# A change to a kernel

A Trainium2 kernel in Tile for eight cores. Each change is traced through the code before it is run; then its result is given, and at the end why.

## The inputs

From the reference program:

~~~python
D_MODEL = 1024
BATCH = 1
SEQ = 1024
DEPTH = 1
N_HEADS = 16
HEAD_DIM = 64
MIX_WIDTH = N_HEADS * HEAD_DIM
N_MIXERS = 2
SB_Q_BLOCK = 128
MOBA_BLOCK = 256
MOBA_TOPK = 3
MOBA_Q_CHUNK = 32
REL_BUCKETS = 32
REL_MAX_DIST = 128
LN_EPS = 1e-5
DEEPNORM_ALPHA = (2.0 * DEPTH) ** 0.25
DEEPNORM_BETA = (8.0 * DEPTH) ** -0.25
NEG_INF = -1e30
kernel_name = "hybrid_stickbreak_moba_deepnorm"
_drawn_inputs = setup_float32
def setup_float32(seed: int = 0) -> dict:
    key = jax.random.key(0)
    kx, kin, kout, kg, kb, kr = jax.random.split(key, 6)
    x = jax.random.normal(kx, (BATCH, SEQ, D_MODEL), jnp.float32)
    w_in = jax.random.normal(kin, (DEPTH, D_MODEL, 4 * MIX_WIDTH), jnp.float32) * D_MODEL ** -0.5
    w_out = (jax.random.normal(kout, (DEPTH, MIX_WIDTH, D_MODEL), jnp.float32)
             * MIX_WIDTH ** -0.5 * DEEPNORM_BETA)
    ln_g = 1.0 + 0.02 * jax.random.normal(kg, (DEPTH, D_MODEL), jnp.float32)
    ln_b = 0.02 * jax.random.normal(kb, (DEPTH, D_MODEL), jnp.float32)
    rel_table = 0.2 * jax.random.normal(kr, (REL_BUCKETS, N_HEADS), jnp.float32)
    return {"x": x, "w_in": w_in, "w_out": w_out, "ln_g": ln_g, "ln_b": ln_b,
            "rel_table": rel_table}
def setup_float32(seed=0):
    import zlib
    import numpy as np
    out = dict(_drawn_inputs(seed))
    spreads = {}
    factors = {}
    for name, (base, spread) in spreads.items():
        noise = np.random.default_rng([zlib.crc32(name.encode()), seed]).standard_normal(out[name].shape)
        drawn = base * np.exp(spread * noise) if base else spread * noise
        out[name] = __import__('jax').numpy.asarray(drawn.astype(out[name].dtype))
    for name, factor in factors.items():
        out[name] = (out[name] * factor).astype(out[name].dtype)
    return out
def setup_inputs():
    return {k: jnp.asarray(v).astype(jnp.bfloat16) for k, v in setup_float32(0).items()}
~~~

## The kernel

This version passes the check below.

~~~python
from contextlib import ExitStack
import concourse.bass as bass
import concourse.tile as tile
from concourse import mybir
from concourse.kernels.custom_comms.operand import DstId, remote_transfer
from concourse.libnrt import PhysicalAddress, logical_to_physical_core_id
from concourse.replica_groups import get_dma_mask_from_physical
F32 = mybir.dt.float32
BF = mybir.dt.bfloat16
AF = mybir.ActivationFunctionType
ALU = mybir.AluOpType
ET = mybir.EngineType
ALPHA = 2.0 ** 0.25
EPS = 1e-5
CORES = [list(range(8))]
GROUPS = [(256, 512), (0, 256), (768, 1024), (512, 768)]
def input_shard_spec():
    return {}
def kernel(tc, ins, outs):
    nc = tc.nc
    x, w_in, w_out = ins["x"], ins["w_in"], ins["w_out"]
    out = outs[0]
    PS = bass.MemoryType.PSUM
    NG = len(GROUPS)
    with ExitStack() as es:
        cp = es.enter_context(tc.tile_pool(name="const", bufs=1))
        wp = es.enter_context(tc.tile_pool(name="work", bufs=1))
        ep = es.enter_context(tc.tile_pool(name="wexp", bufs=4))
        pp = es.enter_context(tc.tile_pool(name="psum", bufs=1, space=PS))
        uid = [0]
        def bank(i, shape, dt, name):
            uid[0] += 1
            return pp.tile(shape, dt, name=f"{name}{uid[0]}", offset=2048 * i)
        es.enter_context(tc.manual_schedule(engines={ET.PE, ET.Activation, ET.Pool, ET.SP, ET.DVE}))
        ident = cp.tile([128, 128], BF, name="ident")
        negone = cp.tile([128, 128], BF, name="negone")
        negtri = cp.tile([128, 128], BF, name="negtri")
        ones1 = cp.tile([128, 128], BF, name="ones1")
        nhalf = cp.tile([128, 1], F32, name="nhalf")
        warm = cp.tile([128, 512], BF, name="warm")
        nc.vector.memset(warm[:], 0.0)
        nc.vector.memset(ones1[:], 1.0)
        nc.vector.memset(negone[:], -1.0)
        nc.vector.memset(nhalf[:], -0.5)
        nc.gpsimd.affine_select(out=ident[:], in_=ones1[:], pattern=[[1, 128]], base=0,
                                channel_multiplier=-1, compare_op=ALU.is_equal, fill=0.0)
        nc.gpsimd.affine_select(out=negtri[:], in_=negone[:], pattern=[[-1, 128]], base=0,
                                channel_multiplier=1, compare_op=ALU.is_ge, fill=0.0)
        big = cp.tile([128, 4, 128], BF, name="big")
        keep = cp.tile([128, 4, 128], BF, name="keep")
        nc.vector.memset(big[:], 1e30)
        nc.gpsimd.affine_select(out=keep[:], in_=big[:], pattern=[[0, 4], [1, 128]], base=0,
                                channel_multiplier=-1, compare_op=ALU.is_gt, fill=0.0)
        wps = bank(0, [128, 512], F32, "wps")
        for _ in range(5):
            nc.tensor.matmul(wps[:], lhsT=warm[:, :128], rhs=warm[:], start=True, stop=True)
        xs = wp.tile([128, 2, 1024], BF, name="xs")
        xo = wp.tile([96, 1024], BF, name="xo")
        w = wp.tile([128, 4, 8, 128], BF, name="w")
        wo = wp.tile([128, 8, 1024], BF, name="wo")
        wv = w_in[0].rearrange("(c p) (t e) -> t p c e", p=128, t=4)
        dma = nc.sync.dma_start
        for r in range(2):
            dma(out=xs[:, r, :], in_=x[0][128 * r:128 * r + 128])
        pid = nc.sync.partition_id()
        apid = nc.scalar.partition_id()
        for i, (eng, p) in enumerate(((nc.scalar, apid), (nc.scalar, apid), (nc.sync, pid))):
            eng.dma_start(out=xo[32 * i:32 * i + 32, :], in_=x[0][bass.ds(p * 32 + 256 * (i + 1), 32), :])
        def load_w(t):
            dma(out=w[:, t], in_=wv[t][:, :, bass.ds(pid * 128, 128)])
        load_w(0)
        load_w(1)
        split = []
        for a, b in GROUPS:
            rows = (b - a) // 8
            split.append((rows, 128 // rows))
        avg, tot = {}, {}
        for rows, nq in sorted(set(split)):
            m = cp.tile([128, 128], F32, name=f"avg{nq}")
            for q in range(nq):
                sl = m[:, rows * q:rows * (q + 1)]
                nc.vector.tensor_scalar(sl, ident[:, 0:rows], 1.0 / nq, None, ALU.mult)
                for k in range(1, nq):
                    nc.vector.scalar_tensor_tensor(sl, ident[:, rows * k:rows * (k + 1)], 1.0 / nq, sl,
                                                   ALU.mult, ALU.add)
            avg[nq] = m
            tot[nq] = cp.tile([128, 128], F32, name=f"tot{nq}")
            nc.vector.tensor_scalar(tot[nq][:], m[:], nq / 1024.0, None, ALU.mult)
        mine, ev, ob, og = [], [], [], []
        for (a, b), (rows, nq) in zip(GROUPS, split):
            mine.append(wp.tile([128, 8, rows], BF, name=f"mine{a}"))
            ev.append(wp.tile([128, 8, rows], BF, name=f"ev{a}"))
            ob.append(wp.tile([128, 1024 // nq], BF, name=f"ob{a}"))
            og.append(wp.tile([rows, 8, 1024], BF, name=f"og{a}"))
        mx = wp.tile([128, 96, 8], BF, name="mx")
        xg = [wp.tile([128, 256, 8], BF, name=f"xg{i}") for i in range(3)]
        cc = es.enter_context(tc.collective(replica_groups=CORES, sems=2 * NG + 3,
                                            shared_outs=[t[:] for t in ev + og + xg]))
        xT = [wp.tile([128, 4, 256], BF, name=f"xT{i}") for i in range(2)]
        qT = wp.tile([128, 1024], BF, name="qT")
        kT = wp.tile([128, 1024], BF, name="kT")
        gT = wp.tile([128, 1024], F32, name="gT")
        V = wp.tile([128, 8, 128], BF, name="V")
        nacc, nz = [0], [0]
        deferred = []
        def flush():
            for f in deferred:
                f()
            deferred.clear()
        def acc_tile(shape, name):
            nacc[0] += 1
            return bank(4 + nacc[0] % 2, shape, F32, name)
        def transpose_rb(r):
            cols = slice(128 * r, 128 * r + 128)
            for hf in range(2):
                pT = bank(4 + 2 * r + hf, [128, 4, 128], BF, "pT")
                for i in range(4):
                    dc = 4 * hf + i
                    nc.tensor.transpose(pT[:, i, :], xs[:, r, 128 * dc:128 * dc + 128], ident[:])
                (nc.vector.tensor_copy if hf == 0 else nc.scalar.copy)(xT[hf][:, :, cols], pT[:])
        def transpose_own():
            for hf in range(2):
                pT = bank(2 + hf, [128, 4, 96], BF, "pO")
                for i in range(4):
                    dc = 4 * hf + i
                    nc.tensor.transpose(pT[:, i, :], xo[:, 128 * dc:128 * dc + 128], ident[0:96, 0:96])
                (nc.vector.tensor_copy if hf == 0 else nc.scalar.copy)(
                    mx[:, :, 4 * hf:4 * hf + 4], pT[:].rearrange("p d r -> p r d"))
            incs = []
            for i in range(3):
                incs.append(cc.remote_dma_broadcast_einops(
                    xg[i][:].rearrange("p (r j) d -> p r (j d)", r=8),
                    mx[:, 32 * i:32 * i + 32, :].rearrange("p j d -> p (j d)"),
                    remote_sem=cc.sems[2 * NG + i], repeat="R p f -> S p R f"))
            for i in range(3):
                cc.wait_inc(cc.sems[2 * NG + i], incs[i], acquire=[xg[i][:]])
        def xcols(p, dc):
            return xT[dc // 4][:, dc % 4, :] if p == 0 else xg[p - 1][:, :, dc]
        def xblock(r, dc):
            p, o = r // 2, r % 2
            return xT[dc // 4][:, dc % 4, 128 * o:128 * o + 128] if p == 0 else xg[p - 1][:, 128 * o:128 * o + 128, dc]
        def proj_T(t, dst, scale, p):
            acc = acc_tile([128, 256], "acc")
            for dc in range(8):
                nc.tensor.matmul(acc[:], lhsT=w[:, t, dc, :], rhs=xcols(p, dc), start=dc == 0, stop=dc == 7)
            nc.vector.tensor_scalar(dst[:, 256 * p:256 * p + 256], acc[:], scale, None, ALU.mult)
            flush()
        def proj_V(p):
            acc = acc_tile([128, 2, 128], "accv")
            for i in range(2):
                for dc in range(8):
                    nc.tensor.matmul(acc[:, i, :], lhsT=xblock(2 * p + i, dc), rhs=w[:, 2, dc, :],
                                     start=dc == 0, stop=dc == 7)
            nc.vector.tensor_scalar(V[:, 2 * p:2 * p + 2, :], acc[:], 0.5, None, ALU.mult)
            flush()
        def proj_G(p):
            proj_T(3, gT, 1.0, p)
        def proj_QK(p):
            proj_T(0, qT, 0.125, p)
            proj_T(1, kT, 1.0, p)
        def span(c, kb):
            lo = max(128 * kb, 512 * c)
            return lo, 512 * (c + 1) - lo
        def qk(zt, kb, lo, n, stop):
            for h in range(2):
                nc.tensor.matmul(zt[:, h, :n], lhsT=kT[64 * h:64 * h + 64, 128 * kb:128 * kb + 128],
                                 rhs=qT[64 * h:64 * h + 64, lo:lo + n], start=True, stop=stop)
        sp, fold = {}, {}
        def softplus_steps(c, kbs):
            zts = []
            for kb in kbs:
                lo, n = span(c, kb)
                nz[0] += 1
                zt = bank(2 * (nz[0] % 2), [128, 2, 512], F32, "zs")
                qk(zt, kb, lo, n, True)
                zts.append(zt)
            for kb, zt in zip(kbs, zts):
                lo, n = span(c, kb)
                s = wp.tile([128, 2, n], BF, name=f"sp{c}_{kb}")
                nc.scalar.activation(s[:], zt[:, :, :n], AF.Softplus)
                if kb >= 4 * c:
                    nc.gpsimd.affine_select(out=s[:, :, 0:128], in_=s[:, :, 0:128], pattern=[[0, 2], [1, 128]],
                                            base=0, channel_multiplier=-1, compare_op=ALU.is_gt, fill=0.0)
                sp[c, kb] = s
                if kb > 0:
                    deferred.append(lambda kb=kb, s=s, n=n: fold_step(c, kb, s, n))
        def fold_step(c, kb, s, n):
            t = wp.tile([128, n], BF, name=f"fold{c}_{kb}")
            nc.vector.tensor_tensor(t[0:64, :], s[0:64, 0, :], s[64:128, 0, :], ALU.add)
            nc.vector.tensor_tensor(t[64:128, :], s[64:128, 1, :], s[0:64, 1, :], ALU.add)
            if kb < 4 * c + 3:
                prev = fold[c, kb]
                pn = prev.shape[1]
                nc.vector.tensor_tensor(t[:, n - pn:], t[:, n - pn:], prev[:], ALU.add)
            fold[c, kb - 1] = t
        transpose_rb(0)
        transpose_rb(1)
        transpose_own()
        proj_QK(0)
        nc.vector.tensor_copy(w[0:1, 2, 0, 0:1], qT[0:1, 0:1])
        load_w(2)
        load_w(3)
        dma(out=wo[:], in_=w_out[0].rearrange("(c p) f -> p c f", p=128))
        xres = []
        for a, b in GROUPS:
            rows = (b - a) // 8
            nq = 128 // rows
            xr = wp.tile([128, 1024 // nq], BF, name=f"xr{a}")
            for q in range(nq):
                dma(out=xr[rows * q:rows * (q + 1), :],
                    in_=x[0][bass.ds(pid * rows + a, rows), 1024 // nq * q:1024 // nq * (q + 1)])
            xres.append(xr)
        lngb = {}
        for rows, nq in sorted(set(split)):
            f = 1024 // nq
            lg = cp.tile([128, f], BF, name=f"lg{nq}")
            lb = cp.tile([128, f], BF, name=f"lb{nq}")
            for t, src in ((lg, ins["ln_g"]), (lb, ins["ln_b"])):
                for q in range(nq):
                    dma(out=t[rows * q:rows * (q + 1), :], in_=src[0:1, f * q:f * (q + 1)].broadcast_to([rows, f]))
            lngb[nq] = (lg, lb)
        proj_QK(1)
        proj_T(0, qT, 0.125, 2)
        softplus_steps(0, [3, 2])
        proj_T(1, kT, 1.0, 2)
        softplus_steps(0, [1, 0])
        proj_QK(3)
        proj_V(3)
        softplus_steps(1, [7, 6])
        proj_V(2)
        proj_V(1)
        softplus_steps(1, [5, 4])
        proj_G(3)
        proj_G(2)
        softplus_steps(1, [3, 2])
        proj_G(1)
        softplus_steps(1, [1])
        proj_G(0)
        softplus_steps(1, [0])
        proj_V(0)
        gate = wp.tile([128, 1024], F32, name="gate")
        th = wp.tile([128, 1024], F32, name="th")
        def make_tanh(a, b):
            nc.scalar.activation(th[:, a:b], gT[:, a:b], AF.Tanh, scale=0.5)
        def slots(g):
            return [(g, kb) for kb in range(GROUPS[g][1] // 128 - 2, -1, -2)]
        def geometry(g, k0):
            a, b = GROUPS[g]
            res, off = [], 0
            for kb in (k0, k0 + 1):
                lo = max(128 * kb, a)
                res.append((kb, lo, b - lo, off))
                off += b - lo
            return res, off
        ne = [0]
        def logits(batch):
            zs = []
            for g, k0 in batch:
                a, b = GROUPS[g]
                c = a // 512
                zt = bank(2 * (ne[0] % 3), [128, 2, 512], F32, "ze")
                ne[0] += 1
                zs.append(zt)
                geo, cols = geometry(g, k0)
                for kb, lo, n, off in geo:
                    for h in range(2):
                        hp = slice(64 * h, 64 * h + 64)
                        nc.tensor.matmul(zt[:, h, off:off + n], lhsT=kT[hp, 128 * kb:128 * kb + 128],
                                         rhs=qT[hp, lo:lo + n], start=off == 0, stop=False, skip_group_check=True)
                for kb, lo, n, off in geo:
                    clo = max(lo, 128 * (kb + 1))
                    if clo < b:
                        ft = fold[c, kb]
                        co = clo - (512 * (c + 1) - ft.shape[1])
                        for h in range(2):
                            hp = slice(64 * h, 64 * h + 64)
                            nc.tensor.matmul(zt[:, h, off + clo - lo:off + n], lhsT=negone[hp, :],
                                             rhs=ft[hp, co:co + b - clo], start=False, stop=False,
                                             skip_group_check=True)
            res = []
            for (g, k0), zt in zip(batch, zs):
                a, b = GROUPS[g]
                c = a // 512
                geo, cols = geometry(g, k0)
                for kb, lo, n, off in geo:
                    so = lo - span(c, kb)[0]
                    for h in range(2):
                        nc.tensor.matmul(zt[:, h, off:off + n], lhsT=negtri[:], rhs=sp[c, kb][:, h, so:so + n],
                                         start=False, stop=off > 0, skip_group_check=True)
                wt = ep.tile([128, 2, 512], BF, name="wt", tag="wt")
                nc.scalar.activation(wt[:, :, :cols], zt[:, :, :cols], AF.Exp)
                res.append((g, k0, wt))
            return res
        oaccs = {}
        def masks(items):
            for g, k0, wt in items:
                if k0 * 128 >= GROUPS[g][0]:
                    for _, _, _, off in geometry(g, k0)[0]:
                        nc.vector.tensor_tensor(wt[:, :, off:off + 128], wt[:, :, off:off + 128], keep[:, 0:2, :],
                                                ALU.min)
        def make_gate(a, b):
            nc.vector.scalar_tensor_tensor(gate[:, a:b], th[:, a:b], 1.0, gT[:, a:b], ALU.add, ALU.mult)
        def av(items):
            for g, k0, wt in items:
                a, b = GROUPS[g]
                if not oaccs:
                    oall = bank(6, [128, 2, 256], F32, "oacc")
                    for i in range(3):
                        oaccs[i] = oall[:, i % 2, :]
                if g not in oaccs:
                    oaccs[g] = bank(2, [128, 256], F32, "oacc")
                oacc = oaccs[g]
                geo, _ = geometry(g, k0)
                for kb, lo, n, off in reversed(geo):
                    first = kb == b // 128 - 1
                    pieces = [(0, 128), (128, n - 128)] if kb * 128 >= a and not first else [(0, n)]
                    for po, m in pieces:
                        o = lo - a + po
                        for h in range(2):
                            nc.tensor.matmul(oacc[64 * h:64 * h + 64, o:o + m], lhsT=V[:, kb, 64 * h:64 * h + 64],
                                             rhs=wt[:, h, off + po:off + po + m], start=first, stop=kb == 0,
                                             skip_group_check=True)
                if k0 == 0:
                    send_rows(g, oacc)
        def send_rows(g, oacc):
            a, b = GROUPS[g]
            nc.vector.tensor_tensor(mine[g][:].rearrange("p s f -> p (s f)"), oacc[:, :b - a],
                                    gate[:, a:b], ALU.mult)
            inc = cc.remote_dma_broadcast_einops(ev[g][:], mine[g][:], remote_sem=cc.sems[2 * g],
                                                 rearrange="R p S f -> S p R f")
            cc.wait_inc(cc.sems[2 * g], inc, acquire=[ev[g][:]])
        ys, hs, mvs, pms, rss = {}, {}, {}, {}, {}
        def out_proj(g, bk):
            rows, nq = split[g]
            f = 1024 // nq
            yb = bank(bk, [128, 512], F32, "y")
            y, pms[g] = yb[:, :f], yb[:, f:f + 2]
            for R in range(8):
                for q in range(nq):
                    nc.tensor.matmul(y[rows * q:rows * (q + 1), :], lhsT=ev[g][:, R, :],
                                     rhs=wo[:, R, f * q:f * (q + 1)], start=R == 0, stop=R == 7,
                                     tile_position=(0, rows * q))
            ys[g] = y
        def stats(g, on_act):
            a, b = GROUPS[g]
            rows, nq = split[g]
            f = 1024 // nq
            h = wp.tile([128, f], F32, name=f"h{a}")
            mv = cp.tile([128, 2], F32, name=f"mv{a}")
            if on_act:
                nc.vector.scalar_tensor_tensor(h[:], xres[g][:], ALPHA, ys[g], ALU.mult, ALU.add,
                                               accum_out=mv[:, 0:1])
                sq = wp.tile([128, f], F32, name=f"sq{a}")
                nc.scalar.activation(sq[:], h[:], AF.Square, accum_out=mv[:, 1:2])
            else:
                nc.vector.scalar_tensor_tensor(h[:], xres[g][:], ALPHA, ys[g], ALU.mult, ALU.add)
                st = cp.tile([128, 6], F32, name=f"st{a}")
                nc.vector.bn_stats(st[:], h[:])
                nc.vector.bn_aggr(mv[:], st[:])
                nc.vector.scalar_tensor_tensor(mv[:, 1:2], mv[:, 0:1], mv[:, 0:1], mv[:, 1:2], ALU.mult, ALU.add)
            hs[g], mvs[g] = h, (mv, (tot if on_act else avg)[nq])
        def row_moments(g):
            mv, m = mvs[g]
            nc.tensor.matmul(pms[g], lhsT=m[:], rhs=mv[:], start=True, stop=True)
        def scale(g):
            a, b = GROUPS[g]
            lg, lb = lngb[split[g][1]]
            h = hs[g]
            mu = cp.tile([128, 2], F32, name=f"mu{a}")
            nc.vector.tensor_copy(mu[:], pms[g])
            vv = cp.tile([128, 1], F32, name=f"vv{a}")
            nc.vector.scalar_tensor_tensor(vv[:], mu[:, 0:1], mu[:, 0:1], mu[:, 1:2], ALU.mult, ALU.subtract,
                                           reverse1=True)
            nc.vector.tensor_scalar(vv[:], vv[:], 0.0, EPS, ALU.max, ALU.add)
            rs = cp.tile([128, 1], F32, name=f"rs{a}")
            nc.gpsimd.tensor_tensor(rs[:], vv[:], nhalf[:], ALU.pow)
            nc.vector.scalar_tensor_tensor(h[:], h[:], mu[:, 0:1], lg[:], ALU.subtract, ALU.mult)
            rss[g] = rs
        def final_scale(g):
            lb = lngb[split[g][1]][1]
            nc.vector.scalar_tensor_tensor(ob[g][:], hs[g][:], rss[g][:], lb[:], ALU.mult, ALU.add)
        def part(mask, q, n):
            bits = [i for i in range(16) if mask >> i & 1]
            return sum(1 << i for i in bits[q::n])
        def rows_out(*gs):
            for arm in tc.SwitchCoreId([ET.Pool, ET.SP]):
                me = arm.logical % 8
                phys = [logical_to_physical_core_id(arm.logical - me + r, arm.node_id_4) for r in range(8)]
                cores = [get_dma_mask_from_physical(p, phys[0]) for p in phys]
                dst = PhysicalAddress.from_phys(phys[0], node_id=arm.node_id_4)
                for g in gs:
                    rows, nq = split[g]
                    f = 1024 // nq
                    cc.remote_dma_fused([
                        remote_transfer(dst_ids=[DstId(rid=dst.rid, pnc=dst.pnc)], dma_engine_mask=part(cores[me], q, nq),
                                        remote_sem=cc.sems[2 * g + 1].sem, src=ob[g][rows * q:rows * (q + 1), :],
                                        dst=og[g][:, me, f * q:f * (q + 1)])
                        for q in range(nq)])
                if me == 0:
                    for g in gs:
                        (a, b), (rows, nq) = GROUPS[g], split[g]
                        cc.wait_inc(cc.sems[2 * g + 1], sum(m.bit_count() for m in cores),
                                    acquire=[og[g][:]])
                        ov = out[0, a:b, :].rearrange("(r p) f -> p r f", p=rows)
                        dma(out=ov, in_=og[g][:])
        A, B, C, D = [slots(g) for g in range(4)]
        flush()
        make_tanh(0, 512)
        w0 = logits(A)
        masks(w0)
        w1 = logits([B[0], C[0]])
        make_gate(0, 512)
        av(w0)
        masks(w1)
        make_tanh(512, 1024)
        w2 = logits(C[1:3])
        av(w1[:1])
        out_proj(0, 7)
        av(w1[1:])
        stats(0, False)
        make_gate(512, 1024)
        w3 = logits([C[3], D[0]])
        row_moments(0)
        scale(0)
        av(w2)
        masks(w3)
        final_scale(0)
        w4 = logits(D[1:3])
        av(w3)
        out_proj(1, 7)
        av(w4[:1])
        stats(1, True)
        av(w4[1:])
        rows_out(0)
        out_proj(2, 3)
        stats(2, True)
        row_moments(1)
        scale(1)
        out_proj(3, 6)
        stats(3, True)
        final_scale(1)
        rows_out(1)
        row_moments(2)
        scale(2)
        row_moments(3)
        scale(3)
        final_scale(2)
        final_scale(3)
        rows_out(2, 3)
~~~

## The check

Each version is built for the chip and then run in the instruction-level simulator with its race detector on. The run must end, and the outputs must be finite and agree with the reference within bounds. A version can fail by a data race, a semaphore race, a deadlock, NaN or inf, wrong values, a read of memory that it has not written, or a refusal by the build. The simulator fills memory that was never written with NaN and refuses most reads of bytes that still belong to an earlier tile. Tile gives a tile its slot at its first write; tiles of one tag take their slots in the order in which the code first writes them, while other ready work may be reordered; a deadlock over slots is found when the kernel is built.

## Change 1, to the kernel above

~~~diff
--- before.py
+++ after.py
@@ -362,7 +362,7 @@
         def row_moments(g):
             mv, m = mvs[g]
             nc.tensor.matmul(pms[g], lhsT=m[:], rhs=mv[:], start=True, stop=True)
-        def scale(g):
+        def scale(g, between=None):
             a, b = GROUPS[g]
             lg, lb = lngb[split[g][1]]
             h = hs[g]
@@ -374,11 +374,13 @@
             nc.vector.tensor_scalar(vv[:], vv[:], 0.0, EPS, ALU.max, ALU.add)
             rs = cp.tile([128, 1], F32, name=f"rs{a}")
             nc.gpsimd.tensor_tensor(rs[:], vv[:], nhalf[:], ALU.pow)
+            if between is not None:
+                final_scale(between)
             nc.vector.scalar_tensor_tensor(h[:], h[:], mu[:, 0:1], lg[:], ALU.subtract, ALU.mult)
             rss[g] = rs
-        def final_scale(g):
+        def final_scale(g, eng=nc.vector):
             lb = lngb[split[g][1]][1]
-            nc.vector.scalar_tensor_tensor(ob[g][:], hs[g][:], rss[g][:], lb[:], ALU.mult, ALU.add)
+            eng.scalar_tensor_tensor(ob[g][:], hs[g][:], rss[g][:], lb[:], ALU.mult, ALU.add)
         def part(mask, q, n):
             bits = [i for i in range(16) if mask >> i & 1]
             return sum(1 << i for i in bits[q::n])
@@ -438,12 +440,11 @@
         scale(1)
         out_proj(3, 6)
         stats(3, True)
-        final_scale(1)
+        final_scale(1, nc.gpsimd)
         rows_out(1)
         row_moments(2)
         scale(2)
         row_moments(3)
-        scale(3)
-        final_scale(2)
+        scale(3, 2)
         final_scale(3)
         rows_out(2, 3)
~~~

### Trace

1. The hunks, in order.
 - `def scale(g, between=None)`: signature only.
 - Inside `scale`: an optional `final_scale(between)` after the Pool `pow` and before the in-place update of `h`. It touches `ob`, `hs`, `rss` and `lb` of group `between`.
 - `final_scale(g, eng=nc.vector)`: the engine becomes a parameter; the operands stay.
 - `final_scale(1, nc.gpsimd)`: the write of `ob[1]` moves from DVE to Pool.
 - `scale(3, 2)` replaces `scale(3)` and `final_scale(2)`: the write of `ob[2]` moves ahead of the update of `hs[3]` on DVE.
 - No pool, tag, bank, shape or semaphore index changes.

2. Shapes. GROUPS are (256,512), (0,256), (768,1024), (512,768). Each has `rows = 256 // 8 = 32`, `nq = 128 // 32 = 4`, `f = 256`. For g=1: `ob[1]` is [128,256] bf16, `hs[1]` [128,256] fp32, `rss[1]` [128,1] fp32 and `lb` [128,256] bf16. All start at partition 0, and `ob[1]`, `hs[1]` and `lb` have equal free sizes. `lngb[4]` is the only entry and serves every group.

3. Name resolution. `scale` calls `final_scale`, which is defined after it. Is the name bound when called? The only call with `between` set is `scale(3, 2)` at the end of the body, after both definitions have run, so the closure finds it. The default `eng=nc.vector` is evaluated at the `def`, where `nc` exists. `final_scale(0)`, `final_scale(2)` and `final_scale(3)` keep DVE.

4. Memory legality of the Pool instruction. The Trainium skill's PSUM page says GpSimd cannot touch PSUM. Is any operand of `eng.scalar_tensor_tensor(ob[g][:], hs[g][:], rss[g][:], lb[:], ALU.mult, ALU.add)` in PSUM? `ob` and `hs` come from `wp`, `rss` and `lb` from `cp`; both pools are default SBUF. The PSUM value `ys[1]` was consumed in `stats(1, True)` by DVE, and `pms[1]` was copied to `mu` by DVE. No PSUM operand reaches Pool.

5. Opcode legality on Pool. The kernel already runs a two-input `nc.gpsimd.tensor_tensor` with `ALU.pow`, and `affine_select`. A `scalar_tensor_tensor` on Pool has no other use here. The Trainium skill does not list it for that engine, nor does it exclude it; it says only that two-input elementwise work there is slower. Mult and add on fp32 and bf16 are ordinary elementwise operations. This remains a residual risk of a build refusal, which no printed line decides.

6. Who writes the Pool operands before the read?
 - `lb`: four DMAs of `ln_b` slices, partitions 0–31, 32–63, 64–95 and 96–127, so all 128 are filled.
 - `hs[1]`: `stats(1, True)` writes `h`; `scale(1)` rewrites it in place on DVE as (h − mu)·lg.
 - `rss[1]`: Pool's `pow` in `scale(1)`, assigned by `rss[g] = rs`.
 `scale(1)` precedes `final_scale(1, nc.gpsimd)` with `out_proj(3, 6)` and `stats(3, True)` between. The DVE-to-Pool dependency on `hs[1]` is now cross-engine. `manual_schedule` fixes the order per engine, while Tile still records accesses and makes the semaphores; the kernel already relies on that for `vv` (DVE to Pool) and `rs` (Pool to DVE).

7. Pool to Pool on `rs`. The GPSIMD page warns that consecutive Pool instructions are no barrier between Q7 cores when one reads partitions that a different core wrote. The `pow` writes partition p of `rs` and the new instruction reads partition p of `rs`, so core k reads what core k wrote. The warned case does not arise.

8. Consumer of `ob[1]`. `rows_out(1)` sends `src=ob[g][rows * q:rows * (q + 1), :]` for q = 0..3: partitions 0–31, 32–63, 64–95 and 96–127. The writer was DVE and is now Pool, and `tc.SwitchCoreId([ET.Pool, ET.SP])` suggests that Pool or SP issues the send. Could queue order alone be taken as enough if Pool issues it? Queue order would not be completion. The source is passed as a tile access, so a RAW dependency on the Pool write is recorded as it was for DVE. The body of `remote_dma_fused` is not printed; the printed lines show a tracked read, and Tile supplies the completion wait. The suspicion closes on that tracking, though less firmly than when the writer was DVE.

9. Overwrite hazards. Does anything write `hs[1]`, `rss[1]` or `lb` after the Pool read? `h`, `rs` and `ob` carry names with `{a}`, so each group has its own tile in a `bufs=1` pool; `lb` is never rewritten. Later DVE work touches `mu768`, `vv768`, `h768`, `h512` and the like. There is no WAR pair.

10. Deadlock on Pool. Order on Pool after the change: `rows_out(0)`, pow1, final_scale(1), `rows_out(1)`, pow2, pow3, `rows_out(2, 3)`. final_scale(1) waits for DVE's update of `h0`. DVE's order up to there is stats(2), then mu, vv and the update in `scale(1)`; that update does not read `rs`, so it needs no Pool result of this group. No cycle.
 On core 0 Pool or SP may stop at `cc.wait_inc(cc.sems[2 * g + 1], ...)`. For g=0 that needs sends from all cores, whose `ob[0]` come from DVE before. For g=1 it needs each core's Pool final_scale(1), which sits before that core's own `rows_out(1)`. All exchanges of `ev` were issued in `send_rows`, earlier in the body. So no core needs a later step of core 0.

11. The interleaving in `scale(3, 2)`. DVE order: mu3, vv3 (two instructions), final_scale(2), update of `hs[3]`; then final_scale(3). final_scale(2) waits for pow2. Pow2 needs vv2, written by DVE in `scale(2)`, earlier. Pow3 needs vv3, earlier on DVE than final_scale(2). DVE waits on pow2, and Pool reaches pow2 after `rows_out(1)`, which needs no later DVE instruction of any core by step 10. It closes.
 Does final_scale(2) read finished data? `hs[2]` was updated in `scale(2)` and `rss[2]` was assigned there, before `row_moments(3)`. Does `rss[3] = rs` happen before final_scale(3)? Yes, at the end of `scale(3, 2)`.

12. PSUM. `pms[2]` lies in bank 3 and `pms[3]` in bank 6. Their readers are the two `tensor_copy(mu[:], ...)` lines, whose order is unchanged. The inserted instruction reads no PSUM, so no new bank pair appears.

13. Values. For group 1, Pool computes h·rs + lb with the same two operations in the same order and rounds to bf16 on output. The GPSIMD page calls its ordinary elementwise path fp32. A difference of at most rounding may follow. For group 2 the arithmetic is identical.

14. Ports. DVE instructions with two SBUF inputs contend with Pool reads of SBUF. The SBUF page calls this an exclusive lock that blocks the loser; it costs time and does not alter data.

15. Semaphores. The wait counts `sum(m.bit_count() for m in cores)` and the masks of `part` are untouched, and each group keeps its own semaphore 2g+1. No new increment is added to those.

16. Weighing. The riskiest new access is Pool's write of `ob[1]` followed by the remote send of it, closed by the tracked `src=ob[g][...]` read. Next is the acceptance of `scalar_tensor_tensor` on Pool: its operands are all SBUF with matching shapes, and no printed line forbids it. The moved DVE instruction has all its inputs earlier. The forecast is a pass, with a build refusal as the main remaining doubt.

Verdict before the run: it passes the check (chance of passing: 77 in 100).

### Result

The version was refused by the build.

~~~text
ValueError: I-1599: Engine Pool is invalid for TensorScalarPtr instruction. Must be DVE. A scalar_tensor_tensor runs only on the Vector engine (DVE), and the compiler refuses the program. Use nc.vector.scalar_tensor_tensor
~~~

## Trying a fix

The message refuses a TensorScalarPtr instruction on engine Pool and says that scalar_tensor_tensor runs only on DVE. The call final_scale(1, nc.gpsimd) passes Pool as eng, and eng.scalar_tensor_tensor(ob[g][:], ...) issues that instruction there. Step 5 of the trace left exactly this refusal open. Every other scalar_tensor_tensor, the ones from final_scale(0), final_scale(2) and final_scale(3) included, is on nc.vector. A repair needs a Pool form of h times rs plus lb. The kernel already builds nc.gpsimd.tensor_tensor for the pow, so a multiply and an add of that kind keep group 1 on Pool. Returning the call to nc.vector would also build, but would undo this aim. rs is broadcast along the free dimension.

~~~diff
--- before.py
+++ after.py
@@ -379,7 +379,12 @@
             nc.vector.scalar_tensor_tensor(h[:], h[:], mu[:, 0:1], lg[:], ALU.subtract, ALU.mult)
             rss[g] = rs
-        def final_scale(g, eng=nc.vector):
+        def final_scale(g, on_pool=False):
             lb = lngb[split[g][1]][1]
-            eng.scalar_tensor_tensor(ob[g][:], hs[g][:], rss[g][:], lb[:], ALU.mult, ALU.add)
+            if on_pool:
+                f = 1024 // split[g][1]
+                nc.gpsimd.tensor_tensor(hs[g][:], hs[g][:], rss[g][:].broadcast_to([128, f]), ALU.mult)
+                nc.gpsimd.tensor_tensor(ob[g][:], hs[g][:], lb[:], ALU.add)
+            else:
+                nc.vector.scalar_tensor_tensor(ob[g][:], hs[g][:], rss[g][:], lb[:], ALU.mult, ALU.add)
         def part(mask, q, n):
             bits = [i for i in range(16) if mask >> i & 1]
@@ -441,5 +446,5 @@
         out_proj(3, 6)
         stats(3, True)
-        final_scale(1, nc.gpsimd)
+        final_scale(1, True)
         rows_out(1)
         row_moments(2)
~~~

Pool now receives only tensor_tensor instructions, a kind that the kernel already builds there. All operands are in SBUF and start at partition 0, so each core reads back its own partitions, and Tile tracks hs[1] and ob[1]. The product stays fp32 before the add, and no tile or semaphore count is added. The doubts are the zero-step broadcast of an SBUF operand and the mixed fp32 and bf16 add on Pool. A pass is the likelier outcome. Chance of passing: 86 in 100.

The patched version passed the check.

The run confirms that Pool takes two `tensor_tensor` instructions here, with the zero-step operand and the mixed-dtype add; the patched version was not run on a chip. The patch cures the fault for the check and keeps group 1 on Pool and `scale(3, 2)`. The sentence "Pool now receives only tensor_tensor instructions" holds only for the final step of group 1, since Pool still runs the kernel's `affine_select` instructions as well. The patch gives up the single fused instruction.

## Why change 1 failed

The deciding rule is about the instruction form: a scalar_tensor_tensor belongs to the Vector engine alone, wherever its operands lie. The rule comes from the build's message. Before the change the line in `final_scale` named `nc.vector` itself, so no caller could send it elsewhere. Memory, shape and ordering play no part, and `scale(3, 2)` stays in the patched version, which passed, so the reordering was not at fault.

On a chip. The build refuses this version, so no program exists and nothing reaches a chip.

The trace in hindsight. Step 5 went wrong. It raised the right question, whether Pool accepts `scalar_tensor_tensor`, and left it open with "Mult and add on fp32 and bf16 are ordinary elementwise operations". That took the arithmetic for the test, where the instruction form decides: the message refuses every `scalar_tensor_tensor` on Pool. Step 16 then read "no printed line forbids it" as leave to pass. The printed code gave a hint: every `scalar_tensor_tensor` in the kernel before the change is on `nc.vector`, while Pool's two-input arithmetic is the plain `nc.gpsimd.tensor_tensor(rs[:], vv[:], nhalf[:], ALU.pow)`. That is a hint only; the rule itself comes from the message.

Step 10 also misdescribed `cc.wait_inc`: it does not stop Pool or SP, but only announces a count that later accesses to `og[g]` on this core wait for. Its finding of no cycle is unaffected.

To carry over. When a change moves an instruction to another engine, check that this engine takes that instruction form, apart from whether its operands and arithmetic suit the engine. A `scalar_tensor_tensor` belongs on the Vector engine only; the patched version, which passed, uses two `tensor_tensor` instructions on Pool instead, the first with the per-partition scalar broadcast along the free dimension.
